# A change to a kernel

A Trainium2 kernel in Tile. Each change is traced through the code before it is run; then its result is given, and at the end why.

## The inputs

From the reference program:

~~~python
D_MODEL = 1024
BATCH = 1
SEQ = 256
DEPTH = 2
HEAD_DIM = 64
NSA_HEADS = 8
NSA_KV_HEADS = 2
NSA_GROUP = NSA_HEADS // NSA_KV_HEADS
RET_HEADS = 8
CMP_BLOCK = 32
CMP_STRIDE = 16
CMP_HIDDEN = 256
SEL_BLOCK = 64
N_SELECT = 16
N_LOCAL_SEL = 2
WINDOW = 512
Q_BLOCK = 128
RET_CHUNK = 128
D_FF = 3584
N_EXPERTS = 8
TOP_K = 2
PLE_DIM = 256
EPS = 1e-6
NEG_INF = -1e30
BIG = 1e9
N_DENSE = (DEPTH + 1) // 2
N_MOE = DEPTH // 2
NSA_Q_COLS = NSA_HEADS * HEAD_DIM
NSA_KV_COLS = NSA_KV_HEADS * HEAD_DIM
NSA_GATE_COLS = 3 * NSA_HEADS
RET_COLS = RET_HEADS * HEAD_DIM
SPLIT_SIZES = (NSA_Q_COLS,) + (NSA_KV_COLS,) * 6 + (NSA_GATE_COLS,) + (RET_COLS,) * 4
IN_COLS = NSA_Q_COLS + 6 * NSA_KV_COLS + NSA_GATE_COLS + 4 * RET_COLS
MIX_WIDTH = NSA_Q_COLS + RET_COLS
kernel_name = "hybrid_nsa_retention_moe_ple"
_drawn_inputs = setup_inputs
def setup_inputs(seed: int = 0) -> dict:
    key = jax.random.key(seed)
    k = jax.random.split(key, 21)
    nrm = lambda kk, shape, scale: jax.random.normal(kk, shape, jnp.float32) * scale
    gain = lambda kk, shape: 1.0 + 0.01 * jax.random.normal(kk, shape, jnp.float32)
    return {
        "x": nrm(k[0], (BATCH, SEQ, D_MODEL), 1.0),
        "p": nrm(k[1], (DEPTH, BATCH, SEQ, PLE_DIM), 1.0),
        "w_in": nrm(k[2], (DEPTH, D_MODEL, IN_COLS), D_MODEL ** -0.5),
        "w_out": nrm(k[3], (DEPTH, MIX_WIDTH, D_MODEL), MIX_WIDTH ** -0.5),
        "g_mix": gain(k[4], (DEPTH, D_MODEL)),
        "g_ffn": gain(k[5], (DEPTH, D_MODEL)),
        "g_ple": gain(k[6], (DEPTH, D_MODEL)),
        "g_final": gain(k[7], (D_MODEL,)),
        "cmp_pos": nrm(k[8], (DEPTH, 2, CMP_BLOCK, HEAD_DIM), 0.1),
        "cmp_w1": nrm(k[9], (DEPTH, 2, CMP_BLOCK, HEAD_DIM, CMP_HIDDEN), (CMP_BLOCK * HEAD_DIM) ** -0.5),
        "cmp_w2": nrm(k[10], (DEPTH, 2, CMP_HIDDEN, HEAD_DIM), CMP_HIDDEN ** -0.5),
        "ret_gn": gain(k[11], (DEPTH, RET_COLS)),
        "ffn_gate": nrm(k[12], (N_DENSE, D_MODEL, D_FF), D_MODEL ** -0.5),
        "ffn_up": nrm(k[13], (N_DENSE, D_MODEL, D_FF), D_MODEL ** -0.5),
        "ffn_down": nrm(k[14], (N_DENSE, D_FF, D_MODEL), D_FF ** -0.5),
        "moe_router": nrm(k[15], (N_MOE, D_MODEL, N_EXPERTS), D_MODEL ** -0.5),
        "moe_gate": nrm(k[16], (N_MOE, N_EXPERTS, D_MODEL, D_FF), D_MODEL ** -0.5),
        "moe_up": nrm(k[17], (N_MOE, N_EXPERTS, D_MODEL, D_FF), D_MODEL ** -0.5),
        "moe_down": nrm(k[18], (N_MOE, N_EXPERTS, D_FF, D_MODEL), D_FF ** -0.5),
        "ple_proj": nrm(k[19], (DEPTH, PLE_DIM, D_MODEL), PLE_DIM ** -0.5),
        "ple_gate": nrm(k[20], (DEPTH, D_MODEL, D_MODEL), D_MODEL ** -0.5),
    }
def setup_inputs(seed=0):
    import zlib
    import numpy as np
    out = dict(_drawn_inputs(seed))
    spreads = {}
    factors = {'g_ple': 200.0, 'g_final': 188.901, 'ret_gn': 10.033, 'g_ffn': 5.103, 'cmp_pos': 3.239}
    for name, (base, spread) in spreads.items():
        noise = np.random.default_rng([zlib.crc32(name.encode()), seed]).standard_normal(out[name].shape)
        drawn = base * np.exp(spread * noise) if base else spread * noise
        out[name] = __import__('jax').numpy.asarray(drawn.astype(out[name].dtype))
    for name, factor in factors.items():
        out[name] = (out[name] * factor).astype(out[name].dtype)
    return out
~~~

## The kernel

This version passes the check below. Parts that the changes do not touch are left out, as marked.

~~~python
from contextlib import ExitStack
import numpy as np
import concourse.bass as bass
import concourse.tile as tile
from concourse import mybir
from concourse._compat import with_exitstack
F32 = mybir.dt.float32
F32R = mybir.dt.float32r
I32 = mybir.dt.int32
AF = mybir.ActivationFunctionType
ALU = mybir.AluOpType
AX = mybir.AxisListType
S, D, FF, NE, PLE = 256, 1024, 3584, 8, 256
DEPTH = 2
KC = D // 128
NT = S // 128
FCH = FF // 512
CAP = 128
# ... lines 19 to 69 left out
    at, o = {}, 0
    for n in names:
        at[n] = (o, o + small[n].shape[1])
# ... lines 73 to 75 left out
def trunk(ctx: ExitStack, tc: tile.TileContext, a, cst, at, out, stop=None):
    nc = tc.nc
    ctx.enter_context(nc.allow_non_contiguous_dma(reason="strided parameter loads")) if hasattr(
        nc, "allow_non_contiguous_dma") else None
    base = ctx.enter_context(tc.tile_pool(name="base", bufs=1))
    rawp = ctx.enter_context(tc.tile_pool(name="rawp", bufs=RAWS))
    hip = ctx.enter_context(tc.tile_pool(name="hip", bufs=PARTS))
    lop = ctx.enter_context(tc.tile_pool(name="lop", bufs=PARTS))
    nrm = ctx.enter_context(tc.tile_pool(name="nrm", bufs=1))
    small = ctx.enter_context(tc.tile_pool(name="small", bufs=2))
    psw = ctx.enter_context(tc.tile_pool(name="psw", bufs=4, space=bass.MemoryType.PSUM))
    psa = ctx.enter_context(tc.tile_pool(name="psa", bufs=4, space=bass.MemoryType.PSUM))
    def bank(n=512):
        w = psw.tile([128, 512], F32, name="w")
        return w
    def acc():
        w = psa.tile([128, 512], F32, name="acc")
        return w
    h = base.tile([128, NT, D], F32, name="h")
    pack = base.tile([128, cst["pack"].shape[1]], F32, name="pack")
    K = {n: pack[:, o0:o1] for n, (o0, o1) in at.items()}
    ident = K["ident"]
# ... lines 98 to 108 left out
    def rest_in(N):
# ... lines 110 to 113 left out
        rows = nrm.tile([128, 128], F32, name="junk")
# ... lines 115 to 118 left out
    def transpose_rows(rows):
        pg = bank()
# ... lines 121 to 124 left out
    marks = {}
    def load(src, shape, pool=rawp, size=2048):
        n = shape[0] * shape[1]
        raw = pool.tile([128, size], F32, name="raw")
        v = raw[:, :n].rearrange("p (a b) -> p a b", b=shape[1])
        nc.sync.dma_start(v, src)
        return raw, v
# ... lines 132 to 137 left out
    def split(raw, shape, cuts=2, behind=(), pools=(hip, lop)):
        n = shape[0] * shape[1]
        m = raw.shape[1]
        hi = pools[0].tile([128, m], F32R, name="hi")
        lo = pools[1].tile([128, m], F32R, name="lo")
        for j in range(cuts):
            c = slice(j * n // cuts, (j + 1) * n // cuts)
            b = behind[j] if j < len(behind) else (None, None)
            order(nc.scalar.copy(hi[:, c], raw[:, c]), b[0])
            order(nc.vector.tensor_tensor(lo[:, c], raw[:, c], hi[:, c].bitcast(F32), op=ALU.subtract), b[1])
        return tuple(x[:, :n].rearrange("p (a b) -> p a b", b=shape[1]) for x in (hi, lo))
    def weights(src, shape, cuts=2, behind=()):
        raw, _ = load(src, shape)
        return split(raw, shape, cuts, behind)
    def part(w, kk, cols=slice(None)):
        return pair(w, slice(None), kk, cols)
    def mm3(o, l, r, start, stop, skip=False, behind=None):
        order(nc.tensor.matmul(o, l[0], r[0], start=start, stop=False, skip_group_check=skip), behind)
        nc.tensor.matmul(o, l[0], r[1], start=False, stop=False, skip_group_check=skip)
        nc.tensor.matmul(o, l[1], r[0], start=False, stop=stop, skip_group_check=skip)
    def pair(x, *ix):
        return x[0].__getitem__(ix), x[1].__getitem__(ix)
# ... lines 160 to 167 left out
        for _ in range(3):
# ... lines 169 to 172 left out
    class Norm:
        def __init__(self, src):
            self.src = src
            self.g = nrm.tile([128, D], F32, name="gb")
# ... lines 177 to 181 left out
        def half(self, t, n):
            if self.x is None:
                self.x = nrm.tile([128, NT, D], F32, name="xn")
            ns = slice(n * 512, (n + 1) * 512)
            marks["x"] = nc.vector.tensor_tensor(self.x[:, t, ns], h[:, t, ns], self.g[:, ns], op=ALU.mult)
            junk = nrm.tile([128, 512], F32, name="junk")
            nc.scalar.activation(junk, h[:, t, ns], AF.Square, scale=1.0 / 32.0, accum_out=self.ss[:, t, n:n + 1])
        def begin(self):
            self.hi = nrm.tile([128, KC, S], F32R, name="xhi")
            self.lo = nrm.tile([128, KC, S], F32R, name="xlo")
            return self.hi, self.lo
        def tile(self, t):
            q = slice(t * 128, (t + 1) * 128)
            for b in range(KC // 4):
                p = bank()
                for j in range(4):
                    k = 4 * b + j
                    nc.tensor.transpose(p[:, j * 128:(j + 1) * 128], self.x[:, t, k * 128:(k + 1) * 128], ident)
                pv = p.rearrange("p (k s) -> p k s", k=4)
                ks = slice(4 * b, 4 * b + 4)
                nc.scalar.copy(self.hi[:, ks, q], pv)
                nc.vector.tensor_tensor(self.lo[:, ks, q], pv, self.hi[:, ks, q].bitcast(F32), op=ALU.subtract)
        def factors(self, t, times=()):
            x, y, w, v = (small.tile([128, 1], F32, name="r1_" + c) for c in "xywv")
            it = small.tile([128, 1], I32, name="r1_i")
            ss = self.ss[:, t]
            nc.vector.scalar_tensor_tensor(x, ss[:, 0:1], EPS, ss[:, 1:2], op0=ALU.add, op1=ALU.add)
            nc.vector.tensor_scalar(it, x.bitcast(I32), 1, None, op0=ALU.arith_shift_right)
            nc.vector.tensor_scalar(y.bitcast(I32), it, -1.0, float(0x5f3759df), op0=ALU.mult, op1=ALU.add)
            nc.vector.scalar_tensor_tensor(w, y, y, x, op0=ALU.mult, op1=ALU.mult)
            nc.vector.scalar_tensor_tensor(y, w, -3.0, y, op0=ALU.add, op1=ALU.mult)
            nc.vector.scalar_tensor_tensor(w, y, y, x, op0=ALU.mult, op1=ALU.mult)
            nc.vector.scalar_tensor_tensor(v, w, -40.0 / 3.0, w, op0=ALU.add, op1=ALU.mult)
            nc.vector.scalar_tensor_tensor(y, v, 80.0, y, op0=ALU.add, op1=ALU.mult)
            r = small.tile([128, 1 + len(times)], F32, name=f"r{t}")
            for j, c in enumerate((1.0,) + tuple(times)):
                nc.vector.tensor_scalar(r[:, j:j + 1], y, c * -3.0 / 256.0, None, op0=ALU.mult)
            return [r[:, j:j + 1] for j in range(1 + len(times))]
    def along(rs):
# ... lines 221 to 225 left out
        R = nrm.tile([128, S], F32, name="R")
        nc.vector.tensor_copy(R, p[:, 0:S])
        return R
    def to_pair(pool, src, shape, name, bufs=None):
        hi = pool.tile(shape, F32R, name=name + "h", bufs=bufs)
        lo = pool.tile(shape, F32R, name=name + "l", bufs=bufs)
        nc.scalar.copy(hi, src)
        nc.vector.tensor_tensor(lo, src, hi.bitcast(F32), op=ALU.subtract)
        return hi, lo
    def accumulate(src, nk, lhs, finish, early=None):
        po = [[acc(), acc()] for t in range(NT)]
# ... lines 237 to 241 left out
        held = []
        for u in range(nu):
            w = weights(src(u), (2, 1024))
            held.append((u, w))
            if u < nu - 2 and not (early and u == 0):
                for t in range(NT):
                    if early and t:
                        early()
                        early = None
# ... lines 251 to 262 left out
    def residual(N, rs=None):
        def finish(t, n, p):
            hs = h[:, t, n * 512:(n + 1) * 512]
# ... lines 266 to 271 left out
    def mixer(i, pool, N, after, between, then):
# ... lines 273 to 303 left out
        R = along(rs)
        w = cols(512, 512)
        pk = [bank(), bank()]
        pk = [pk[c // 2][:, (c % 2) * 256:(c % 2 + 1) * 256] for c in (2, 3, 0, 1)]
# ... lines 308 to 310 left out
        for kv in range(2):
# ... lines 312 to 315 left out
            for g in range(2):
                for par in range(2):
                    sp = pk[2 + kv][g * 64:(g + 1) * 64, 0:1]
                    ap = bass.AP(tensor=sp.tensor, offset=sp.offset + par, ap=[sp.ap[0], [2, 16], [16, 15]])
                    dst = b[par * 64:(par + 1) * 64, :, g * 16:g * 16 + 15]
# ... lines 321 to 324 left out
        for br, src in ((2, pk[0]), (1, pk[1])):
# ... lines 326 to 341 left out
        for kv in range(2):
            pu = acc()
            wv = a["cmp_w1"][i, kv].rearrange("(j a) d n -> (a d) j n", a=2)
            for u in range(2):
                raw, v = load(wv[:, 8 * u:8 * u + 8, :], (8, 256))
# ... lines 347 to 368 left out
        gates = pool.tile([128, NT, 24], F32, name="gates")
# ... lines 370 to 372 left out
        nc.vector.tensor_scalar(gates, gates, 1.0, None, op0=ALU.add)
# ... lines 374 to 411 left out
        nc.scalar.activation(lcv, lcv, AF.Exp, scale=-1.0)
# ... lines 413 to 424 left out
        for t in range(NT):
            nk = 128 * (t + 1)
            po = acc()
            pov = po.rearrange("p (c q) -> p c q", c=4)
            for bi, br in enumerate((2, 1)):
                for g in range(2):
                    P = pool.tile([128, 4, nk], F32, name="P", bufs=3)
                    mn = small.tile([128, 4], F32, name="mn")
                    sm = small.tile([128, 4], F32, name="sm")
# ... lines 434 to 451 left out
                    for kc in range(t + 1):
                        pp = acc()
                        for c in range(4):
                            nc.tensor.transpose(pp[:, c * 128:(c + 1) * 128], P[:, c, kc * 128:(kc + 1) * 128], ident)
                        pT = pool.tile([128, 512], F32, name="pT", bufs=2)
                        if (g + kc) % 2:
                            nc.vector.tensor_copy(pT, pp)
                        else:
                            nc.scalar.copy(pT, pp)
                        nc.tensor.matmul(po[g * 64:(g + 1) * 64, :], vsw[:, kc, br - 1, g * 64:(g + 1) * 64], pT,
                                         start=(bi == 0 and kc == 0), stop=False, tile_position=(0, 64 * g),
                                         skip_group_check=True)
            if t == 0:
                ppt = acc()
                for t2 in range(NT):
                    nc.tensor.transpose(ppt[:, t2 * 128:(t2 + 1) * 128], lc[:, t2].rearrange("p c g n -> p (c g n)"), ident)
                pcT = pool.tile([128, NT, 128], F32, name="us0")
                nc.scalar.copy(pcT.rearrange("p t q -> p (t q)"), ppt[:, 0:256])
# ... lines 470 to 473 left out
            nc.scalar.copy(mn_[0], pov)
            nc.vector.tensor_tensor(mn_[1], pov, mn_[0].bitcast(F32), op=ALU.subtract)
            mns.append(mn_)
        wq = cols(1816, 512)
        wb = [bank(), bank()]
        proj_t(wq, [(wb[c // 2][:, (c % 2) * 256:(c % 2 + 1) * 256], slice(c * 128, (c + 1) * 128), c % 2 == 0)
                    for c in range(4)])
        qrT = pool.tile([128, 4, S], F32, name="qrT")
        for c2 in range(2):
            nc.scalar.copy(qrT[:, 2 * c2:2 * c2 + 2].rearrange("p c s -> p (c s)"), wb[c2])
        wk = cols(2328, 512)
        wb = [bank(), bank()]
        proj_t(wk, [(wb[c // 2][:, (c % 2) * 256:(c % 2 + 1) * 256], slice(c * 128, (c + 1) * 128), c % 2 == 0)
                    for c in range(4)])
        krT = nrm.tile([128, 4, S], F32, name="gb")
        for c2 in range(2):
            nc.scalar.copy(krT[:, 2 * c2:2 * c2 + 2].rearrange("p c s -> p (c s)"), wb[c2])
        wg_ = cols(2840, 512)
        wb = [bank(), bank()]
        jobs = [(wb[t], slice(0, 512), t, True) for t in range(2)]
        proj(wg_, jobs, (0,))
        proj(wg_, jobs, (1,), qk)
        sg = pool.tile([128, NT, 512], F32, name="qT")
        for t in range(NT):
            th = pool.tile([128, 512], F32, name="th")
            nc.scalar.activation(th, wb[t], AF.Tanh, scale=f[t][2])
            nc.vector.scalar_tensor_tensor(sg[:, t], th, 1.0, wb[t], op0=ALU.add, op1=ALU.mult)
        dec = nrm.tile([128, 2048], F32, name="xn")
# ... lines 502 to 504 left out
        for s in range(2):
            p = acc()
# ... lines 507 to 511 left out
        for c2 in range(2):
            for s in range(2):
                p = acc()
                pw = p.rearrange("p (c n) -> p c n", c=2)
                for j in range(2):
                    c = 2 * c2 + j
                    nc.tensor.matmul(pw[:, j], krT[s * 64:(s + 1) * 64, c, 0:128], qrT[s * 64:(s + 1) * 64, c, :],
                                     start=True, stop=True)
                dc = dv[:, s, 2 * c2:2 * c2 + 2]
# ... lines 521 to 523 left out
        for t in range(NT):
            p = acc()
            for hd in range(8):
                c, s = hd // 2, hd % 2
                e = slice(hd * 64, hd * 64 + 64)
# ... lines 529 to 533 left out
            nc.vector.tensor_reduce(mu, pw, axis=AX.X, op=ALU.add)
            nc.vector.tensor_scalar(mu, mu, 1.0 / 64, None, op0=ALU.mult)
            ce = cens[:, t]
            nc.vector.tensor_tensor(ce, pw, mu[:, :, None].to_broadcast([128, 8, 64]), op=ALU.subtract)
            sq = pool.tile([128, 8, 64], F32, name="th")
            nc.scalar.activation(sq, ce, AF.Square, scale=f[t][3])
            nc.vector.tensor_reduce(var[:, t], sq, axis=AX.X, op=ALU.add)
            cen.append(ce)
        mr_ = [pool.tile([128, 4, S], F32R, name=z) for z in ("vr", "xs")]
        wo = a["w_out"][i].rearrange("(k p) n -> p k n", p=128)
        prod = accumulate(lambda u: wo[:, 2 * u:2 * u + 2, :], KC,
                            lambda k, t: (pair(mns[t], slice(None), k) if k < 4 else
                                          pair(mr_, slice(None), k - 4, slice(t * 128, (t + 1) * 128))),
                            residual(after()))
        next(prod)
        next(prod)
        for t in range(NT):
# ... lines 551 to 555 left out
            nc.vector.tensor_tensor(cf, cf, sg[:, t], op=ALU.mult)
            p = bank()
            for c in range(4):
                nc.tensor.transpose(p[:, c * 128:(c + 1) * 128], cf[:, c * 128:(c + 1) * 128], ident)
            pw = p.rearrange("p (c q) -> p c q", c=4)
            q = slice(t * 128, (t + 1) * 128)
            for c in range(4):
                g = gT[:, 4 * i + c:4 * i + c + 1]
                nc.scalar.activation(mr_[0][:, c, q], pw[:, c], AF.Copy, scale=g)
                marks["mr"] = nc.vector.scalar_tensor_tensor(mr_[1][:, c, q], pw[:, c], g, mr_[0][:, c, q].bitcast(F32),
                                                              op0=ALU.mult, op1=ALU.subtract)
        for _ in prod:
            pass
    def dense(i, pool, keep, N, after):
# ... lines 570 to 573 left out
        wg = a["ffn_gate"][f].rearrange("(k p) n -> p k n", p=128)
        wu = a["ffn_up"][f].rearrange("(k p) n -> p k n", p=128)
        wd = a["ffn_down"][f].rearrange("(k p) n -> p k n", p=128)
        def up(m):
            pb = {}
            for nm, src in (("g", wg), ("u", wu)):
                pb[nm] = [bank(), bank()]
                for u in range(2):
                    w = weights(src[:, 4 * u:4 * u + 4, m * 512:(m + 1) * 512], (4, 512))
                    for c in range(4):
                        o = pb[nm][c // 2][:, (c % 2) * 256:(c % 2 + 1) * 256]
                        for kk in range(4):
                            mm3(o, part(w, kk, slice(c * 128, (c + 1) * 128)),
                                pair(x, slice(None), 4 * u + kk), start=(u == 0 and kk == 0 and c % 2 == 0),
                                stop=(u == 1 and kk == 3), skip=True)
                if not R:
                    scales()
            hs = []
            for c2 in range(2):
                sg = pool.tile([128, 512], F32, name="fs", bufs=2)
                nc.vector.tensor_tensor(sg.rearrange("p (c s) -> p c s", c=2), pb["g"][c2].rearrange("p (c s) -> p c s", c=2),
                                        R[0][:, None, :].to_broadcast([128, 2, S]), op=ALU.mult)
                nc.scalar.activation(sg, sg, AF.Silu)
                pr = pool.tile([128, 512], F32, name="fp", bufs=2)
                nc.vector.tensor_tensor(pr, sg, pb["u"][c2], op=ALU.mult)
                hs.append(to_pair(pool, pr, [128, 512], "fh", bufs=4))
            return hs
        H, rs, R = {}, [], []
        def scales():
            rs.extend(N.factors(t)[0] for t in range(NT))
            R.append(along(rs))
        def lhs(k, t):
            o = (k % 2) * 256 + t * 128
            return pair(H[k // 4][(k // 2) % 2], slice(None), slice(o, o + 128))
        down = accumulate(lambda u: wd[:, 2 * u:2 * u + 2, :], 4 * FCH, lhs, residual(after(), rs))
        for m in range(FCH):
            H[m] = up(m)
            if m:
                next(down)
                next(down)
        pp = ple_proj(i, pool, keep)
        for _ in down:
            pass
        return pp
    def ple_proj(i, pool, keep, name="pT", bufs=1):
        pin = nrm.tile([128, NT, PLE], F32, name="junk")
        nc.sync.dma_start(pin, a["p"][i, 0].rearrange("(t p) d -> p t d", p=128))
        pb = bank()
        for c in range(2):
            for t in range(NT):
                nc.tensor.transpose(pb[:, c * 256 + t * 128:c * 256 + (t + 1) * 128],
                                    pin[:, t, c * 128:(c + 1) * 128], ident)
        pT = to_pair(pool, pb, [128, 512], name, bufs)
        w = weights(a["ple_proj"][i].rearrange("(k p) n -> p k n", p=128), (2, 1024))
        pp = keep.tile([128, NT, D], F32, name="pp")
        for t in range(NT):
            for n in range(2):
                o = bank()
                for kk in range(2):
                    mm3(o, pair(pT, slice(None), slice(kk * 256 + t * 128, kk * 256 + (t + 1) * 128)),
                        part(w, kk, slice(n * 512, (n + 1) * 512)), start=(kk == 0), stop=(kk == 1))
                nc.scalar.activation(pp[:, t, n * 512:(n + 1) * 512], o, AF.Copy, scale=0.5)
        return pp
    def ple(i, pool, N, pp, after):
        x = N.begin()
        N.tile(0)
        nxt = after()
        rs = []
        def second():
            N.tile(1)
# ... lines 644 to 650 stand in the diff
            nc.vector.tensor_tensor(hs, hs, g, op=ALU.add)
            nxt.half(t, n)
        for _ in accumulate(lambda u: wg[:, 2 * u:2 * u + 2, :], KC,
                            lambda k, t: pair(x, slice(None), k, slice(t * 128, (t + 1) * 128)), finish, second):
            pass
    def moe(i, pool, N, N2, aside):
        f = i // 2
        xhi = nrm.tile([128, NT, D], F32R, name="xhi")
        xlo = nrm.tile([128, NT, D], F32R, name="xlo")
        rs = []
# ... lines 661 to 674 stand in the diff
            for b in range(KC // 4):
                p = bank()
# ... lines 677 to 683 stand in the diff
            marks["lT"] = nc.scalar.copy(lT[:, q], pl[0:NE, q])
            rs.append(N.factors(t)[0])
            plt.append(bank()[:, 0:NE])
# ... lines 687 to 695 stand in the diff
            nc.vector.tensor_tensor(c2, other, mine, op=ALU.is_equal)
            nc.vector.tensor_tensor(c2, c2, tie, op=ALU.mult)
            nc.vector.tensor_tensor(c1, c1, c2, op=ALU.add)
            nc.vector.tensor_reduce(rk, c1, axis=AX.X, op=ALU.add)
            marks["sel"] = nc.vector.tensor_scalar(sel[:, t], rk, 1.5, None, op0=ALU.is_lt)
            pp = bank()[:, 0:NE]
            nc.tensor.matmul(pp, tri[:, 0], sel[:, t], start=True, stop=(t == 0))
            if t:
                nc.tensor.matmul(pp, tri[:, 1], sel[:, 0], start=False, stop=True)
            nc.vector.scalar_tensor_tensor(pos[:, t], pp, 1.0, sel[:, t].bitcast(F32), op0=ALU.add, op1=ALU.mult)
            nc.vector.tensor_scalar(pos[:, t], pos[:, t], -1.0, None, op0=ALU.add)
        pc = bank()[:, 0:NE]
        for t in range(NT):
            nc.tensor.matmul(pc, tri[:, 1], sel[:, t], start=(t == 0), stop=(t == NT - 1))
        nc.vector.tensor_reduce(ovi, pc, axis=AX.X, op=ALU.max)
# ... lines 711 to 717 stand in the diff
            nc.vector.tensor_reduce(mx, lg, axis=AX.X, op=ALU.max)
            nc.vector.tensor_tensor(gate, lg, mx[:, :, None].to_broadcast([128, NT, NE]), op=ALU.subtract)
            nc.scalar.activation(gate, gate, AF.Exp)
            nc.vector.tensor_tensor(gate, gate, sel.bitcast(F32), op=ALU.mult)
            nc.vector.tensor_reduce(mx, gate, axis=AX.X, op=ALU.add)
            nc.vector.reciprocal(mx, mx)
            nc.vector.tensor_tensor(gate, gate, mx[:, :, None].to_broadcast([128, NT, NE]), op=ALU.mult)
            for t in range(NT):
# ... lines 726 to 909 stand in the diff
    def row(name, i):
        return a[name][i:i + 1, :]
    box = {"mix": Norm(row("g_mix", 0))}
    residual_in(box["mix"])
    rows = []
    nc.sync.dma_start(rt, a["moe_router"][0].rearrange("(k p) e -> p k e", p=128))
    def later(key, src):
        def make():
            box[key] = Norm(src).gains()
            return box[key]
        return make
    for i in range(DEPTH):
        with tc.tile_pool(name="mixp", bufs=1) as pool:
            N = box["mix"]
            mixer(i, pool, N, later("ffn", row("g_ffn", i)),
                  (lambda: rows.append(rest_in(N))) if i == 0 else lambda: None,
                  (lambda: transpose_rows(rows[0])) if i == 0 else lambda: None)
        if stop == f"mix{i}":
            return finish()
        with ExitStack() as ctx1:
            def open_pool(name):
                return ctx1.enter_context(tc.tile_pool(name=name, bufs=1))
            if i % 2 == 0:
                keep = open_pool("keep")
                with tc.tile_pool(name="ffnp", bufs=1) as pool:
                    pp = dense(i, pool, keep, box["ffn"], later("ple", row("g_ple", i)))
            else:
                pool = open_pool("moep")
                kept = []
                later("ple", row("g_ple", i))()
                moe(i, pool, box["ffn"], box["ple"], lambda xp: kept.append(ple_proj(i, xp, pool, "fh", 2)))
# ... lines 941 to 947 stand in the diff
    N = box["mix"]
    for t in range(NT):
        r = N.factors(t)[0]
        for n in range(2):
            y = N.x[:, t, n * 512:(n + 1) * 512]
            if n:
                nc.vector.tensor_scalar(y, y, r, None, op0=ALU.mult)
            else:
                nc.scalar.activation(y, y, AF.Copy, scale=r)
            nc.sync.dma_start(out[0, t * 128:(t + 1) * 128, n * 512:(n + 1) * 512], y)
def arrays_of(inputs):
    a = {n: np.ascontiguousarray(v) for n, v in inputs.items()}
    o = np.cumsum((0, 512) + (128,) * 6 + (24,) + (512,) * 4)
    q, kc, vc, ks, vs, kw, vw, gl, qr, kr, vr, gr = (a["w_in"][:, :, o[j]:o[j + 1]] for j in range(12))
    q = q.reshape(DEPTH, D, 2, 4, 64).transpose(0, 1, 3, 2, 4).reshape(DEPTH, D, 512)
    a["w_in"] = np.concatenate((vr, kw, ks, kc, vc, q, vs, vw, gl, qr, kr, gr), axis=2)
    w = a["w_out"].copy()
    w[:, :512] = a["w_out"][:, :512].reshape(DEPTH, 2, 4, 64, D).transpose(0, 2, 1, 3, 4).reshape(DEPTH, 512, D)
    a["w_out"] = w
    return a
def build(nc, a, stop=None):
    feed = {}
    def dram(name, v):
        feed[name] = v
        return nc.dram_tensor(name, v.shape, mybir.dt.from_np(v.dtype), kind="ExternalInput").ap()
    args = {n: dram("in_" + n, v) for n, v in a.items()}
    cs, at = shape_constants()
    cst = {n: dram("cst_" + n, v) for n, v in cs.items()}
    out = nc.dram_tensor("out_y", (1, S, D), F32, kind="ExternalOutput").ap()
    with tile.TileContext(nc) as tc:
        trunk(tc, args, cst, at, out, stop=stop)
    return feed
def kernel(**inputs):
    import concourse.bacc as bacc
    from concourse.bass_utils import run_bass_kernel_spmd
    nc = bacc.Bacc("TRN2", target_bir_lowering=False, num_devices=1)
    feed = build(nc, arrays_of(inputs))
    r = run_bass_kernel_spmd(nc, [feed], core_ids=[0])
    return r.results[0]["out_y"]
~~~

## The check

Each version is built for the chip and then run in the instruction-level simulator with its race detector on. The run must end, and the outputs must be finite and agree with the reference within bounds. A version can fail by a data race, a semaphore race, a deadlock, NaN or inf, wrong values, a read of memory that it has not written, or a refusal by the build. The simulator fills memory that was never written with NaN and refuses most reads of bytes that still belong to an earlier tile. Tile gives a tile its slot at its first write; tiles of one tag take their slots in the order in which the code first writes them, while other ready work may be reordered; a deadlock over slots is found when the kernel is built.

## Change 1, to the kernel above

~~~diff
--- before.py
+++ after.py
@@ -644,7 +644,7 @@
             rs.extend(N.factors(t, (0.5,)) for t in range(NT))
         wg = a["ple_gate"][i].rearrange("(k p) n -> p k n", p=128)
         def finish(t, n, p):
-            g = pool.tile([128, 512], F32, name="pg", bufs=2)
+            g = pool.tile([128, 512], F32, name="fs", bufs=2)
             nc.scalar.activation(g, p, AF.Tanh, scale=rs[t][1])
             nc.vector.scalar_tensor_tensor(g, g, 1.0, pp[:, t, n * 512:(n + 1) * 512], op0=ALU.add, op1=ALU.mult)
             hs = h[:, t, n * 512:(n + 1) * 512]
@@ -661,14 +661,13 @@
         gates = pool.tile([128, NT, NE, 2], F32, name="gate")
         pos = pool.tile([128, NT, NE], F32, name="pos")
         ovi = pool.tile([128, 1], I32, name="ovi")
-        rtr = ExitStack()
-        rp = rtr.enter_context(tc.tile_pool(name="rtr", bufs=1))
         pl = acc()
         sel = pool.tile([128, NT, NE], F32R, name="sel")
         lg = pool.tile([128, NT, NE], F32, name="lg")
-        lT = rp.tile([NE, S], F32, name="lT")
+        lT = nrm.tile([NE, S], F32, name="R")
         tie = K["tie"].rearrange("p (e f) -> p e f", f=NE)
         plt = []
+        cmp = pool.tile([128, NT, 3, NE, NE], F32, name="pp")
         for t in range(NT):
             q = slice(t * 128, (t + 1) * 128)
             xt = []
@@ -677,7 +676,7 @@
                 for j in range(4):
                     k = 4 * b + j
                     nc.tensor.transpose(p[:, j * 128:(j + 1) * 128], N.x[:, t, k * 128:(k + 1) * 128], ident)
-                xt.append(rp.tile([128, 4, 128], F32, name="xft", bufs=4))
+                xt.append(pool.tile([128, 4, 128], F32, name=("fs", "fhh")[t], bufs=2))
                 marks["xt"] = nc.scalar.copy(xt[b].rearrange("p j s -> p (j s)"), p)
             for k in range(KC):
                 nc.tensor.matmul(pl[0:NE, q], rt[:, k, :], xt[k // 4][:, k % 4], start=(k == 0), stop=(k == KC - 1))
@@ -687,9 +686,7 @@
             nc.tensor.transpose(plt[t], lT[:, q], ident[0:NE, 0:NE])
         for t in range(NT):
             nc.vector.tensor_scalar(lg[:, t], plt[t], rs[t], None, op0=ALU.mult)
-            c1 = rp.tile([128, NE, NE], F32, name="c1", bufs=2)
-            c2 = rp.tile([128, NE, NE], F32, name="c2", bufs=2)
-            rk = rp.tile([128, NE], F32, name="rk", bufs=2)
+            c1, c2, rk = cmp[:, t, 0], cmp[:, t, 1], cmp[:, t, 2, 0]
             mine = lg[:, t, :, None].to_broadcast([128, NE, NE])
             other = lg[:, t, None, :].to_broadcast([128, NE, NE])
             nc.vector.tensor_tensor(c1, other, mine, op=ALU.is_gt)
@@ -711,7 +708,6 @@
         for t in range(NT):
             nc.scalar.copy(xhi[:, t], N.x[:, t])
             nc.vector.tensor_tensor(xlo[:, t], N.x[:, t], xhi[:, t].bitcast(F32), op=ALU.subtract)
-        rtr.close()
         def weigh():
             gate = gates[:, :, :, 0]
             mx = pool.tile([128, NT], F32, name="mx")
@@ -726,184 +722,201 @@
                 nc.vector.tensor_copy(gates[:, t, :, 1], rs[t].to_broadcast([128, NE]))
         wg, wu = (a[n][f].rearrange("e (k p) n -> e p k n", p=128) for n in ("moe_gate", "moe_up"))
         wd = a["moe_down"][f].rearrange("e (k p) n -> e p k n", p=128)
-        def experts(shift, xp, nb):
-            def select(e2):
-                sm = xp.tile([128, NT, 2, 128], F32R, name="selm")
+        xp = pool
+        def select(e2):
+            sm = xp.tile([128, NT, 2, 128], F32R, name="selm")
+            for t in range(NT):
+                for j in range(2):
+                    marks["selm"] = nc.vector.tensor_scalar(sm[:, t, j], K["slots"], pos[:, t, 2 * e2 + j:2 * e2 + j + 1],
+                                                            None, op0=ALU.is_equal)
+            xg = [[xp.tile([128, KC, 128], F32R, name="xg" + z, bufs=3) for z in "hl"] for j in range(2)]
+            return [sm, None, None, xg]
+        def factors(e2, G):
+            sm = G[0]
+            G[2] = gs = xp.tile([128, 2, 3], F32, name="gs", bufs=3)
+            p = bank()
+            for j in range(2):
                 for t in range(NT):
-                    for j in range(2):
-                        e = 2 * e2 + j
-                        if shift:
-                            nc.vector.tensor_scalar(sm[:, t, j], K["slots"], float(shift), pos[:, t, e:e + 1],
-                                                    op0=ALU.add, op1=ALU.is_equal)
-                        else:
-                            marks["selm"] = nc.vector.tensor_scalar(sm[:, t, j], K["slots"], pos[:, t, e:e + 1], None, op0=ALU.is_equal)
-                xg = [[xp.tile([128, KC, 128], F32R, name="xg" + z, bufs=3) for z in "hl"] if not shift else None for j in range(2)]
-                return [sm, None, None, xg]
-            def factors(e2, G):
-                sm = G[0]
-                G[2] = gs = xp.tile([128, 2, 3], F32, name="gs", bufs=nb)
+                    nc.tensor.matmul(p[:, 2 * j:2 * j + 2], sm[:, t, j].bitcast(F32), gates[:, t, 2 * e2 + j],
+                                     start=(t == 0), stop=(t == NT - 1))
+            nc.vector.tensor_copy(gs[:, :, 0:2], p[:, 0:4].rearrange("p (j c) -> p j c", j=2))
+            nc.vector.tensor_tensor(gs[:, :, 2], gs[:, :, 0], gs[:, :, 1], op=ALU.mult)
+        def back(G):
+            sm = G[0]
+            G[1] = sT = xp.tile([128, 2, S], F32R, name="selt")
+            p = bank()
+            for j in range(2):
+                for t in range(NT):
+                    nc.tensor.transpose(p[:, j * 256 + t * 128:j * 256 + (t + 1) * 128], sm[:, t, j].bitcast(F32), ident)
+            nc.scalar.copy(sT.rearrange("p j s -> p (j s)"), p)
+        def gather(G, k2, both=False):
+            sm, _, _, xg = G
+            for v, src in enumerate((xhi, xlo)):
                 p = bank()
+                for kk in range(2):
+                    k = 2 * k2 + kk
+                    for t in range(NT):
+                        nc.tensor.matmul(p[:, kk * 256:(kk + 1) * 256], src[:, t, k * 128:(k + 1) * 128],
+                                         sm[:, t].rearrange("p j s -> p (j s)"), start=(t == 0), stop=(t == NT - 1))
+                pk = p.rearrange("p (k j s) -> p k j s", k=2, j=2)
                 for j in range(2):
+                    dst = xg[j][v][:, 2 * k2:2 * k2 + 2]
+                    if both and v:
+                        nc.vector.tensor_copy(dst, pk[:, :, j])
+                    else:
+                        nc.scalar.copy(dst, pk[:, :, j])
+        early, cuts = [], [1]
+        def stretches(src, rows, n):
+            a = 2048 // n
+            for u in range(rows // a):
+                w = weights(src[:, a * u:a * u + a, :], (a, n), *((2, early.pop(0)) if early else (cuts[0],)))
+                for kk in range(a):
+                    yield a * u + kk, part(w, kk)
+        def column(src, e, m, xg, ahead=None):
+            o = bank()
+            for k, w in stretches(src[e, :, :, m * 512:(m + 1) * 512], KC, 512):
+                if ahead is not None and k % 2 == 0:
+                    ahead(k // 2)
+                mm3(o, pair(xg[e % 2], slice(None), k), w, start=(k == 0), stop=(k == KC - 1))
+            return o
+        def turn(sg):
+            p = bank()
+            for c in range(4):
+                nc.tensor.transpose(p[:, c * 128:(c + 1) * 128], sg[:, c * 128:(c + 1) * 128], ident)
+            return to_pair(xp, p, [128, 512], "fh", bufs=2)
+        def down(e, m, hT, pd):
+            for c, w in stretches(wd[e, :, 4 * m:4 * m + 4, :], 4, D):
+                for n in range(2):
+                    mm3(pd[n], pair(hT, slice(None), slice(c * 128, (c + 1) * 128)),
+                        pair(w, slice(None), slice(n * 512, (n + 1) * 512)),
+                        start=(m == 0 and c == 0), stop=(m == FCH - 1 and c == 3))
+        def leave(p, g, y):
+            nc.scalar.activation(y[0], p, AF.Copy, scale=g)
+            nc.vector.scalar_tensor_tensor(y[1], p, g, y[0].bitcast(F32), op0=ALU.mult, op1=ALU.subtract)
+        def scatter(st, y, hs):
+            p = bank()[:, 0:hs.shape[-1]]
+            nc.tensor.matmul(p, st, y[0], start=True, stop=False)
+            nc.tensor.matmul(p, st, y[1], start=False, stop=True)
+            nc.vector.tensor_tensor(hs, p, hs, op=ALU.add)
+        def tiles(e, y, sT, after=None):
+            for t in range(NT):
+                for n in range(2):
+                    scatter(sT[:, e % 2, t * 128:(t + 1) * 128], y[n], h[:, t, n * 512:(n + 1) * 512])
+                    if after is not None:
+                        after(t, n)
+        def spill():
+            sm = xp.tile([128, NT, 2, 128], F32R, name="selm")
+            st = nrm.tile([128, S], F32R, name="R")
+            gs = xp.tile([128, 2, 3], F32, name="gs", bufs=3)
+            xg = nrm.tile([128, 2, KC, 128], F32R, name="xn")
+            raw = nrm.tile([128, 512], F32, name="junk")
+            wt = xp.tile([128, 3, 512], F32R, name="pp")
+            sg = xp.tile([128, 512], F32, name="fs", bufs=2)
+            fh = [xp.tile([128, 512], F32R, name="fh" + z, bufs=2) for z in "hl"]
+            pd = [acc(), acc()]
+            w, y = (wt[:, 0], wt[:, 1]), (wt[:, 2, 0:256], wt[:, 2, 256:512])
+            def fetch(src):
+                nc.sync.dma_start(raw, src)
+                nc.scalar.copy(w[0], raw)
+                nc.vector.tensor_tensor(w[1], raw, w[0].bitcast(F32), op=ALU.subtract)
+            for e in range(NE):
+                for t in range(NT):
+                    nc.vector.tensor_scalar(sm[:, t, 0], K["slots"], float(CAP), pos[:, t, e:e + 1],
+                                            op0=ALU.add, op1=ALU.is_equal)
+                p = bank()
+                for t in range(NT):
+                    nc.tensor.transpose(p[:, t * 128:(t + 1) * 128], sm[:, t, 0].bitcast(F32), ident)
+                nc.scalar.copy(st, p[:, 0:S])
+                p = bank()
+                for t in range(NT):
+                    nc.tensor.matmul(p[:, 0:2], sm[:, t, 0].bitcast(F32), gates[:, t, e], start=(t == 0), stop=(t == NT - 1))
+                nc.vector.tensor_copy(gs[:, 0, 0:2], p[:, 0:2])
+                nc.vector.tensor_tensor(gs[:, 0, 2:3], gs[:, 0, 0:1], gs[:, 0, 1:2], op=ALU.mult)
+                for v, src in enumerate((xhi, xlo)):
+                    for k in range(KC):
+                        p = bank()
+                        for t in range(NT):
+                            nc.tensor.matmul(p[:, 0:128], src[:, t, k * 128:(k + 1) * 128], sm[:, t, 0],
+                                             start=(t == 0), stop=(t == NT - 1))
+                        nc.scalar.copy(xg[:, v, k], p[:, 0:128])
+                for m in range(FCH):
+                    po = []
+                    for src in (wg, wu):
+                        po.append(bank())
+                        for k in range(KC):
+                            fetch(src[e, :, k, m * 512:(m + 1) * 512])
+                            mm3(po[-1], (xg[:, 0, k], xg[:, 1, k]), w, start=(k == 0), stop=(k == KC - 1))
+                    nc.scalar.activation(sg, po[0], AF.Silu, scale=gs[:, 0, 1:2])
+                    nc.vector.tensor_tensor(sg, sg, po[1], op=ALU.mult)
+                    p = bank()
+                    for c in range(4):
+                        nc.tensor.transpose(p[:, c * 128:(c + 1) * 128], sg[:, c * 128:(c + 1) * 128], ident)
+                    nc.scalar.copy(fh[0], p)
+                    nc.vector.tensor_tensor(fh[1], p, fh[0].bitcast(F32), op=ALU.subtract)
+                    for c in range(4):
+                        for n in range(2):
+                            fetch(wd[e, :, 4 * m + c, n * 512:(n + 1) * 512])
+                            mm3(pd[n], pair(fh, slice(None), slice(c * 128, (c + 1) * 128)), w,
+                                start=(m == 0 and c == 0), stop=(m == FCH - 1 and c == 3))
+                for b in range(4):
+                    leave(pd[b // 2][:, (b % 2) * 256:(b % 2 + 1) * 256], gs[:, 0, 2:3], y)
                     for t in range(NT):
-                        nc.tensor.matmul(p[:, 2 * j:2 * j + 2], sm[:, t, j].bitcast(F32), gates[:, t, 2 * e2 + j],
-                                         start=(t == 0), stop=(t == NT - 1))
-                nc.vector.tensor_copy(gs[:, :, 0:2], p[:, 0:4].rearrange("p (j c) -> p j c", j=2))
-                nc.vector.tensor_tensor(gs[:, :, 2], gs[:, :, 0], gs[:, :, 1], op=ALU.mult)
-            def back(G):
-                sm = G[0]
-                G[1] = sT = xp.tile([128, 2, S], F32R, name="selt")
-                p = bank()
-                for j in range(2):
-                    for t in range(NT):
-                        nc.tensor.transpose(p[:, j * 256 + t * 128:j * 256 + (t + 1) * 128], sm[:, t, j].bitcast(F32), ident)
-                nc.scalar.copy(sT.rearrange("p j s -> p (j s)"), p)
-            def gather(G, k2, both=False):
-                sm, _, _, xg = G
-                for v, src in enumerate((xhi, xlo)):
-                    p = bank()
-                    for kk in range(2):
-                        k = 2 * k2 + kk
-                        for t in range(NT):
-                            nc.tensor.matmul(p[:, kk * 256:(kk + 1) * 256], src[:, t, k * 128:(k + 1) * 128],
-                                             sm[:, t].rearrange("p j s -> p (j s)"), start=(t == 0), stop=(t == NT - 1))
-                    pk = p.rearrange("p (k j s) -> p k j s", k=2, j=2)
-                    for j in range(2):
-                        if xg[j] is None:
-                            continue
-                        dst = xg[j][v][:, 2 * k2:2 * k2 + 2]
-                        if both and v:
-                            nc.vector.tensor_copy(dst, pk[:, :, j])
-                        else:
-                            nc.scalar.copy(dst, pk[:, :, j])
-            early = [] if shift else [((None, marks["mr"]),) * 2, ((marks["xt"], marks["x"]), (marks["lT"], marks["sel"])),
-                                      ((marks["lT"], marks["sel"]),) * 2]
-            def stretches(src, rows, n):
-                if shift:
-                    a = 1024 // n
-                    for u in range(rows // a):
-                        raw, _ = load(src[:, a * u:a * u + a, :], (a, n), xp, 1024)
-                        w = split(raw, (a, n), 1, (), (xp, xp))
-                        for kk in range(a):
-                            yield a * u + kk, part(w, kk)
-                    return
-                a = 2048 // n
-                for u in range(rows // a):
-                    w = weights(src[:, a * u:a * u + a, :], (a, n), *((2, early.pop(0)) if early else (cuts[0],)))
-                    for kk in range(a):
-                        yield a * u + kk, part(w, kk)
-            def column(src, e, m, xg):
-                o = bank()
-                for k, w in stretches(src[e, :, :, m * 512:(m + 1) * 512], KC, 512):
-                    mm3(o, pair(xg[e % 2], slice(None), k), w, start=(k == 0), stop=(k == KC - 1))
-                return o
-            def turn(sg):
-                p = bank()
-                for c in range(4):
-                    nc.tensor.transpose(p[:, c * 128:(c + 1) * 128], sg[:, c * 128:(c + 1) * 128], ident)
-                return to_pair(xp, p, [128, 512], "fh", bufs=nb)
-            cuts = [1]
-            def down(e, m, hT, pd):
-                for c, w in stretches(wd[e, :, 4 * m:4 * m + 4, :], 4, D):
-                    for n in range(2):
-                        mm3(pd[n], pair(hT, slice(None), slice(c * 128, (c + 1) * 128)), pair(w, slice(None), slice(n * 512, (n + 1) * 512)),
-                            start=(m == 0 and c == 0), stop=(m == FCH - 1 and c == 3))
-            def leave(e, n, pd, gs, y):
-                g = gs[:, e % 2, 2:3]
-                nc.scalar.activation(y[0], pd[n], AF.Copy, scale=g)
-                nc.vector.scalar_tensor_tensor(y[1], pd[n], g, y[0].bitcast(F32), op0=ALU.mult, op1=ALU.subtract)
-            def scatter(e, t, n, y, sT):
-                p = bank()
-                st = sT[:, e % 2, t * 128:(t + 1) * 128]
-                nc.tensor.matmul(p, st, y[0], start=True, stop=False)
-                nc.tensor.matmul(p, st, y[1], start=False, stop=True)
-                hs = h[:, t, n * 512:(n + 1) * 512]
-                nc.vector.tensor_tensor(hs, p, hs, op=ALU.add)
-            prev = left = None
-            def routed(e2, j=None):
-                G = select(e2)
-                if shift:
-                    G[3][j] = [xp.tile([128, KC, 128], F32R, name="xg" + z) for z in "hl"]
-                for k2 in range(KC // 2):
-                    gather(G, k2, True)
-                if shift:
-                    factors(e2, G)
+                        scatter(st[:, t * 128:(t + 1) * 128], y, h[:, t, b * 256:(b + 1) * 256])
+        prev = left = None
+        G = nxt = select(0)
+        late = marks["lT"], marks["selm"]
+        early += [((None, marks["mr"]),) * 2, ((marks["xt"], marks["x"]), late), (late, late), (), (), ()]
+        def ahead(k2):
+            for b in ((0, 1), (2,), (3,), ())[k2]:
+                gather(G, b, True)
+        weigh()
+        for e in range(NE):
+            if e == 3:
+                flag = nc.values_load(ovi[0:1, 0:1], min_val=0, max_val=S)
+                with tc.If(flag > CAP):
+                    spill()
+            G = nxt if e % 2 == 0 else G
+            pd = [acc(), acc()]
+            for m in range(FCH):
+                og = column(wg, e, m, G[3], None if e or m else ahead)
+                if G[2] is None:
+                    factors(0, G)
+                if prev is not None:
+                    pe, pm, psg, ppd, g = prev
+                    hT = turn(psg)
+                if left is not None:
+                    tiles(*left)
+                    left = None
+                ou = column(wu, e, m, G[3])
+                sg = xp.tile([128, 512], F32, name="fs", bufs=2)
+                nc.scalar.activation(sg, og, AF.Silu, scale=G[2][:, e % 2, 1:2])
+                nc.vector.tensor_tensor(sg, sg, ou, op=ALU.mult)
+                if m == 2 and e % 2 == 0:
                     back(G)
-                else:
-                    weigh()
-                return G
-            def drain():
-                e, m, sg, pd, g = prev
-                cuts[0] = 2
-                down(e, m, turn(sg), pd)
-                if shift:
-                    for n in range(2):
-                        y = xp.tile([128, 2, 512], F32R, name="y")
-                        y = y[:, 0], y[:, 1]
-                        leave(e, n, pd, g[2], y)
-                        for t in range(NT):
-                            scatter(e, t, n, y, g[1])
-                    return
-                y = [xp.tile([128, 2, 512], F32R, name="xg" + z, bufs=3) for z in "hl"]
-                y = [(v[:, 0], v[:, 1]) for v in y]
-                for n in range(2):
-                    leave(e, n, pd, g[2], y[n])
-                for t in range(NT):
-                    for n in range(2):
-                        scatter(e, t, n, y[n], g[1])
-                        N2.half(t, n)
-            G = nxt = routed(0, 0)
-            for e in range(NE):
-                if shift and e:
-                    drain()
-                    prev = None
-                    G = routed(e // 2, e % 2)
-                G = nxt if e % 2 == 0 and not shift else G
-                pd = [acc(), acc()]
-                for m in range(FCH):
-                    og = column(wg, e, m, G[3])
-                    if G[2] is None:
-                        factors(0, G)
-                    if prev is not None:
-                        prev = prev[:2] + (turn(prev[2]),) + prev[3:]
-                    if left is not None:
-                        pe, y, sT = left
-                        left = None
-                        for t in range(NT):
-                            for n in range(2):
-                                scatter(pe, t, n, y[n], sT)
-                    ou = column(wu, e, m, G[3])
-                    sg = xp.tile([128, 512], F32, name="fs", bufs=nb)
-                    nc.scalar.activation(sg, og, AF.Silu, scale=G[2][:, e % 2, 1:2])
-                    nc.vector.tensor_tensor(sg, sg, ou, op=ALU.mult)
-                    if not shift:
-                        if m == 2 and e % 2 == 0:
-                            back(G)
-                        if e % 2 and e + 1 < NE:
-                            if m == 1:
-                                nxt = select(e // 2 + 1)
-                                factors(e // 2 + 1, nxt)
-                            elif 2 <= m < 6:
-                                gather(nxt, m - 2)
-                        if e == NE - 1 and m == 2:
-                            aside(xp)
-                    if prev is not None:
-                        pe, pm, hT, ppd, g = prev
-                        down(pe, pm, hT, ppd)
-                        if pm == FCH - 1:
-                            y = nrm.tile([128, 2, 2, 512], F32R, name="xn")
-                            y = [(y[:, n, 0], y[:, n, 1]) for n in range(2)]
-                            for n in range(2):
-                                leave(pe, n, ppd, g[2], y[n])
-                            left = (pe, y, g[1])
-                    prev = (e, m, sg, pd, G)
-            drain()
-        flag = nc.values_load(ovi[0:1, 0:1], min_val=0, max_val=S)
-        with tc.tile_pool(name="ovf", bufs=1) as xp:
-            with tc.If(flag > CAP):
-                weigh()
-                experts(CAP, xp, 1)
-        with tc.tile_pool(name="exp", bufs=1) as xp:
-            experts(0, xp, 2)
+                if e % 2 and e + 1 < NE:
+                    if m == 1:
+                        nxt = select(e // 2 + 1)
+                        factors(e // 2 + 1, nxt)
+                    elif 2 <= m < 6:
+                        gather(nxt, m - 2)
+                if e == NE - 1 and m == 2:
+                    aside(xp)
+                if prev is not None:
+                    down(pe, pm, hT, ppd)
+                    if pm == FCH - 1:
+                        y = nrm.tile([128, 2, 2, 512], F32R, name="xn")
+                        y = [(y[:, n, 0], y[:, n, 1]) for n in range(2)]
+                        for n in range(2):
+                            leave(ppd[n], g[2][:, pe % 2, 2:3], y[n])
+                        left = (pe, y, g[1])
+                prev = (e, m, sg, pd, G)
+        cuts[0] = 2
+        down(e, m, turn(sg), pd)
+        y = [xp.tile([128, 2, 512], F32R, name="xg" + z, bufs=3) for z in "hl"]
+        y = [(v[:, 0], v[:, 1]) for v in y]
+        for n in range(2):
+            leave(pd[n], G[2][:, e % 2, 2:3], y[n])
+        tiles(e, y, G[1], N2.half)
     def finish():
         for t in range(NT):
             nc.sync.dma_start(out[0, t * 128:(t + 1) * 128, :], h[:, t])
@@ -941,7 +954,7 @@
                 pp = kept[0]
             if stop == f"ffn{i}":
                 return finish()
-            ple(i, open_pool("plep"), box["ple"], pp,
+            ple(i, pool if i % 2 else open_pool("plep"), box["ple"], pp,
                 later("mix", row("g_mix", i + 1) if i + 1 < DEPTH else a["g_final"]))
         if stop == f"ple{i}":
             return finish()
~~~

### Trace

**Step 1. The hunks in order.**
- `finish` in `ple`: tag `pg` becomes `fs`, bufs 2.
- Router part of `moe`: pool `rtr` is gone. `lT` moves to tag `R` of `nrm`, the `xft` tiles to `fs`/`fhh`, and `c1, c2, rk` become slices of `cmp` (tag `pp`).
- `rtr.close()` is removed.
- `experts(shift, xp, nb)` is unrolled into one expert loop plus `spill()`, which runs under `tc.If` at `e == 3`. The first gathers move into `column` through `ahead`, `early` grows to six entries, and `weigh` is called once.
- The last hunk gives `ple` the `moep` pool when `i` is odd.

**Step 2. Tag `fs` in the router and in `ple`.** `KC // 4` is 2, so t=0 first-writes two `fs` tiles and t=1 two `fhh` tiles, each [128,4,128] F32, 2048 bytes. Both tags have 2 slots everywhere. Could a third be needed before the first is freed? The matmuls into `pl[0:NE, q]` read each pair and nothing later does, so experts start with both tags free. In `ple`, `g` follows the last `sg`, whose reader is the closing `turn(sg)`. For i=0 the tag lives in a separate pool `plep`.

**Step 3. `lT` and `cmp`.** `lT` is [8,256] in a slot of 1024 bytes per partition. It is written by `nc.scalar.copy(lT[:, q], pl[0:NE, q])` before `nc.tensor.transpose(plt[t], lT[:, q], ...)`. The mixer's `R` was the earlier holder. `cmp[:, t, 0]` is [128,8,8] and `cmp[:, t, 2, 0]` is [128,8]. `c1`, `c2` and `rk` are each written before they are read, and the unwritten rest of plane 2 is never touched. `cmp` takes 1536 bytes and `wt` 6144, under the 8192 of the later `pp`. Their lifetimes follow one another: router, `spill`, then `aside` at e=7.

**Step 4. `early` and ordering edges.** The entries have the form `behind[j]` = (scalar mark, vector mark). `late` is (`lT` on scalar, `selm` on vector), which suits the `hi` copy and the `lo` subtract. Empty tuples fall to `(None, None)`. Six pops serve e=0: two for `wg` m=0, two for `wu` m=0, two for `wg` m=1. Can an edge close a cycle? Every mark is created before the loop, and no marked instruction reads a weight tile of the loop, so the edges point forward. The body of `order` is left out.

**Step 5. `ahead`, first trip.** `column` calls it at k=0, 2, 4, 6. k=0 gathers blocks 0 and 1, covering k 0..3; k=2 gathers block 2 (k 4, 5); k=4 gathers block 3 (k 6, 7); k=6 gathers nothing. Each `xg[e % 2]` column is written before its `mm3`. `gather` uses its own bank while `o` is open. With four `w` slots, `o` holds one and the gather banks drain by copies that depend on nothing later. The open group is in another bank, so a gather's `start` leaves its written bits alone: the Trainium skill, in its PSUM page, limits the clear to the bank and quadrants written.

**Step 6. `weigh` and `factors`.** `weigh()` precedes the loop, so `gates` is complete before `factors(0, G)` after the first column. The old second call, in the overflow branch, is not needed because `spill` also comes later.

**Step 7. Slots at the `If` (e=3).** `prev` is (2, 6, sg, pd, G) and `left` is None, since e=1 was scattered at e=2, m=1.
- `acc`: two of four held by expert 2's `pd`; `spill` takes the other two. Expert 3's pair is first written at m=1, after `spill`'s pair is free.
- `fs`: one held by `prev`, one for `spill`.
- `fhh`/`fhl`: the last `hT` was consumed by `down` at e=2, m=6; both are free.
- `selm`, one slot: pair 1's `back(G)` ran at e=2, m=2, and `select(2)` comes at e=3, m=1.
- `gs`, three slots: pair 1, `spill`; pair 0 was last read by expert 1's `leave`.
- `xn`: expert 1's `y` was read at e=2, m=1; expert 2's comes after the `If`.
- `R`, `junk`, `pp`: earlier holders are finished.

Does anything inside the `If` wait for something after it? No tag gives such a wait.

**Step 8. Inside `spill`.** `fetch` brings [128,512] slices of `wg`, `wu` and `wd`, matching `raw`. `w[0]` is an F32R scalar copy and `w[1]` the vector residue. The reused `raw` and `wt` have tracked write-after-read edges. `xg` is 2·8·128·4 = 8192 bytes, equal to `xn`. `leave` works on 256-column quarters, b=0..3: bank b//2, `h` columns b·256. That covers 1024 once. `p = bank()[:, 0:hs.shape[-1]]` is then 256 wide. No PSUM operand reaches GpSimd, and each vector instruction has at most one PSUM tensor input. Rows with no token get zero selection, so they add zero. `sm[:, t, 1]` and `gs[:, 1]` stay unwritten and unread.

**Step 9. Middle and last trips.** At e=1, m=1, `select(1)` needs two `xgh` slots; of pair 0 only j=1 is still read, so 2+1 fits 3. `selt` is rewritten at even e, m=2, after the `tiles(*left)` of m=1 read it. At e=7, m=2, `aside` takes one `fhh` beside the current `hT`, and `down` then frees that `hT`. After the loop, `down(e, m, turn(sg), pd)` has e=7, m=6, the last `pd` and `G`. Final `y` tiles use free `xg` slots. `N2.half` makes its `xn` tile after expert 6's `y` was scattered. Each `after(t, n)` follows its scatter.

**Step 10. Expert order.** Is any contribution lost? Regular slots cover positions 0..127 for all eight experts, and `spill` covers the rest for all eight, once. `h` is not read as expert input (`xhi`, `xlo` are), so the early spill changes only the order of addition.

**Step 11. Space.** `rtr`, `ovf`, `exp` and the odd `plep` disappear. The former `exp` tiles keep their sizes in `moep`; `cmp` and `wt` hide inside `pp`, and the `nrm` additions inside existing slot sizes. No growth appears.

**Step 12. Forecast.** No fault was found. The riskiest access is `spill`'s use of tags shared with the main loop while expert 2's last `sg` and open `pd` are live. The two remaining `acc` slots and the second `fs` slot close it, with `selm` freed by `if m == 2 and e % 2 == 0: back(G)`. The residual risk is the builder's handling of an `If` in mid-loop. The change is expected to pass.

Verdict before the run: it passes the check (chance of passing: 82 in 100).

### Result

The version passed the check.

## Why change 1 passed

A near version deadlocked:

~~~text
DeadlockException: Deadlock detected!
Tile gb_22837 (needed by I-22839, InstDMACopy from kernel.py::180) is waiting for a slot of tag 'gb' (without tag= or offset=, a tile's tag is its name) of pool 'nrm' (bufs=1); all of that tag's slots are held by gb_5636.
Tile acc_8599 (needed by I-8515, BassTileConditionalBlock from kernel.py::871) is waiting for a slot of tag 'acc' (without tag= or offset=, a tile's tag is its name) of pool 'psa' (bufs=4); only 2 of that tag's slots are held (by acc_7617, acc_7618), but this control-flow block can't start until as many are free as its body uses.
[cut]
~~~

From that version to this one (the hunks that bear on the fault; 5 others are left out):

~~~diff
--- before.py
+++ after.py
@@ -807,10 +808,12 @@
             sm = xp.tile([128, NT, 2, 128], F32R, name="selm")
             st = nrm.tile([128, S], F32R, name="R")
-            gs = xp.tile([128, 2, 3], F32, name="gs", bufs=2)
+            gs = xp.tile([128, 2, 3], F32, name="gs", bufs=3)
             xg = nrm.tile([128, 2, KC, 128], F32R, name="xn")
-            wt = xp.tile([128, 4, 512], F32R, name="pp")
+            raw = nrm.tile([128, 512], F32, name="junk")
+            wt = xp.tile([128, 3, 512], F32R, name="pp")
             sg = xp.tile([128, 512], F32, name="fs", bufs=2)
             fh = [xp.tile([128, 512], F32R, name="fh" + z, bufs=2) for z in "hl"]
-            raw, w, y = wt[:, 0].bitcast(F32), (wt[:, 1], wt[:, 2]), (wt[:, 3, 0:256], wt[:, 3, 256:512])
+            pd = [acc(), acc()]
+            w, y = (wt[:, 0], wt[:, 1]), (wt[:, 2, 0:256], wt[:, 2, 256:512])
             def fetch(src):
                 nc.sync.dma_start(raw, src)
@@ -837,5 +840,4 @@
                                              start=(t == 0), stop=(t == NT - 1))
                         nc.scalar.copy(xg[:, v, k], p[:, 0:128])
-                pd = [acc(), acc()]
                 for m in range(FCH):
                     po = []
~~~

The easiest place to break is the start of `spill()`, entered under `tc.If(flag > CAP)` at `e == 3`. Expert 2's last `down` has not run yet, since it waits in `prev`, so its two `pd` accumulators stay live across the block. Tag `acc` has four slots.

In this version `pd = [acc(), acc()]` stands once in `spill`, before `for e in range(NE)`. The body uses two `acc` slots, and two are free. The `start=` flag on each expert's first matmul restarts those banks, and tracked dependences order that write after the reads in `leave`.

In the near version the same line stood inside the expert loop. Eight experts then make sixteen tiles, which likely rotate through all four slots. The message gives the deciding rule: the block cannot start until as many slots are free as its body uses, and "only 2" are held, by `acc_7617` and `acc_7618`, likely expert 2's pair. Their release needs `down` and `leave`; `down` reads `hT`, whose `fhh` and `fhl` tiles the code first writes after the block's own tiles of those tags, so it cannot run ahead of the block and the wait never ends.

The `gb` line is likely a consequence: `gb_5636`, likely the gains that `N2.half` reads at the end of `moe`, cannot be freed while the block is stuck. The near version differs in other lines too, and no run isolates the moved `pd`.

On a chip. No chip run of this version is shown, and a pass in the simulator leaves that open.

The trace in hindsight. The forecast was right. Step 7 decided it, with "two of four held by expert 2's `pd`; `spill` takes the other two"; the near run confirms that count, though the step did not state that the whole block waits for its slots.
False: step 2, "Both tags have 2 slots everywhere": `dense` gives `fhh` `bufs=4`, in its own pool. Step 11, "The former `exp` tiles keep their sizes": `gs` went from 2 slots to 3, 24 more bytes of data per partition.
The pass settles the doubt in step 12 about an `If` in mid-loop for the build. Step 4 noted that the body of `order` is left out.

To carry over. When a conditional block is moved into a software-pipelined loop, count for each tag the slots its whole body uses against those free while earlier tiles wait for work issued after the block. A tile made anew inside a loop in that body can raise the count to the full `bufs`.
